# A change to a kernel

A Trainium2 kernel in Tile. Each change is traced through the code before it is run; then its result is given, and at the end why.

## The inputs

From the reference program:

~~~python
D_MODEL = 2048
BATCH = 1
SEQ = 512
DEPTH = 1
D_SSM = D_MODEL // 2
D_ATT = D_MODEL - D_SSM
SSM_HEADDIM = 64
SSM_HEADS = D_SSM // SSM_HEADDIM
SSM_GROUPS = 2
SSM_HPG = SSM_HEADS // SSM_GROUPS
SSM_STATE = 128
CONV_WIDTH = 4
CHUNK = 128
D_CONV = D_SSM + 2 * SSM_GROUPS * SSM_STATE
ATT_HEADDIM = 64
ATT_HEADS = D_ATT // ATT_HEADDIM
ATT_KV_HEADS = 2
ATT_QPK = ATT_HEADS // ATT_KV_HEADS
WINDOW = 128
D_KV = ATT_KV_HEADS * ATT_HEADDIM
PEER_HEADS = 8
PEER_KEYS = 128
PEER_EXPERTS = PEER_KEYS * PEER_KEYS
PEER_TOPK = 16
PEER_QDIM = 256
PEER_HALF = PEER_QDIM // 2
PEER_TOKEN_BLOCK = 128
N_MOD = 6
ALPHA = (2.0 * DEPTH) ** 0.25
BETA = (8.0 * DEPTH) ** -0.25
EPS = 1e-5
SPLIT_IDX = (D_SSM,
             D_SSM + D_CONV,
             D_SSM + D_CONV + SSM_HEADS,
             D_SSM + D_CONV + SSM_HEADS + D_ATT,
             D_SSM + D_CONV + SSM_HEADS + D_ATT + D_KV)
D_IN = SPLIT_IDX[-1] + D_KV
kernel_name = "hybrid_ssd_swa_peer_deepnorm_adaln"
~~~

The reference program's inputs, by name, type and shape:

~~~text
x: float32 [1, 512, 2048]
c: float32 [1, 2048]
w_ada: float32 [1, 2048, 12288]
b_ada: float32 [1, 12288]
w_in: float32 [1, 2048, 3856]
conv_w: float32 [1, 4, 1536]
conv_b: float32 [1, 1536]
dt_bias: float32 [1, 16]
a_log: float32 [1, 16]
d_skip: float32 [1, 16]
ssm_norm_g: float32 [1, 1024]
attn_sinks: float32 [1, 16]
attn_norm_g: float32 [1, 1024]
w_out: float32 [1, 2048, 2048]
ln1_g: float32 [1, 2048]
ln1_b: float32 [1, 2048]
peer_w_q: float32 [1, 2048, 2048]
peer_sub_keys: float32 [1, 8, 2, 128, 128]
peer_u: float32 [1, 16384, 2048]
peer_v: float32 [1, 16384, 2048]
ln2_g: float32 [1, 2048]
ln2_b: float32 [1, 2048]
~~~

## The kernel

This version passes the check below. Parts that the changes do not touch are left out, as marked.

~~~python
import math
from contextlib import ExitStack
import numpy as np
import concourse.bass as bass
import concourse.tile as tile
from concourse import mybir
from concourse.masks import make_identity
F32 = mybir.dt.float32
F32R = mybir.dt.float32r
BF16 = mybir.dt.bfloat16
I32 = mybir.dt.int32
U32 = mybir.dt.uint32
AF = mybir.ActivationFunctionType
ALU = mybir.AluOpType
AX = mybir.AxisListType
PSUM = bass.MemoryType.PSUM
P = 128
S = 512
D = 2048
NK = D // P
NB = S // P
H = 16
ALPHA = 2.0 ** 0.25
EPS = 1e-5
NEG = -1.0e30
LOW = -3.0e38
GB = 1
T0 = GB * P
ND = NB - GB
NT = S - T0
U0 = 9
U1 = 112
C_C = 0
C_BADA = 16
C_CW = C_BADA + 64
C_CB = C_CW + 48
C_D = C_CB + 12
C_GS = C_D + 8
C_GA = C_GS + 8
C_L1G = C_GA + 8
C_L1B = C_L1G + 16
NCOL = C_L1B + 16
def make_plan():
    plan = [[] for _ in range(P)]
    def spread(kind, b, steps, t0, t1):
        done = 0
        for i in range(t0, t1):
            want = -(-steps * (i + 1 - t0) // (t1 - t0))
            plan[i].append((kind, b, want - done))
            done = want
# ... lines 51 to 60 left out
class Tags:
    def __init__(self, pool, default=2, **bufs):
        self.pool, self.default, self.bufs, self.alias = pool, default, bufs, {}
    def tile(self, shape, dt, name, tag):
        tag = self.alias.get(tag, tag)
        return self.pool.tile(shape, dt, name=name, tag=tag, bufs=self.bufs.get(tag, self.default))
def body(ctx, tc, I, out, dbg=None):
    nc = tc.nc
    V, A, G, T = nc.vector, nc.scalar, nc.gpsimd, nc.tensor
    def dump(name, ap):
        if dbg is not None and name in dbg:
            nc.sync.dma_start(dbg[name], ap)
    const = ctx.enter_context(tc.tile_pool(name="const", bufs=1))
    hp = ctx.enter_context(tc.tile_pool(name="hp", bufs=1))
    cols = const.tile([P, NCOL], F32, name="cols")
    nc.sync.dma_start(cols, I["cols"])
    smallr = const.tile([P, 48], F32, name="smallr")
    nc.scalar.dma_start(smallr, I["small"].to_broadcast([P, 48]))
    ident = const.tile([P, P], F32, name="ident")
    make_identity(nc, ident)
    ones = const.tile([P, P], F32, name="ones")
    G.memset(ones, 1.0)
    triu = const.tile([P, P], F32, name="triu")
    G.affine_select(triu, ones, pattern=[[1, P]], compare_op=ALU.is_ge, fill=0.0, base=0, channel_multiplier=-1)
    iota = const.tile([P, P], F32, name="iota")
    G.iota(iota, pattern=[[1, P]], base=0, channel_multiplier=0, allow_small_or_imprecise_dtypes=True)
    iotab = const.tile([P, P], BF16, name="iotab")
    V.tensor_copy(iotab, iota)
    shift1 = const.tile([P, 16], F32, name="shift1")
    scale1 = const.tile([P, 16], F32, name="scale1")
    shift2 = const.tile([P, 16], F32, name="shift2")
    scale2 = const.tile([P, 16], F32, name="scale2")
    cs = const.tile([P, 16], F32, name="cs")
# ... lines 94 to 99 left out
    ct_ = const.tile([P, 16], F32, name="ct_")
    ch = const.tile([P, 16], F32, name="ch")
    V.tensor_scalar(ch, cols[:, C_C:C_C + 16], 0.5, None, ALU.mult)
    A.activation(ct_, ch, AF.Tanh)
    V.scalar_tensor_tensor(cs, ct_, 1.0, ch, ALU.add, ALU.mult)
    def split(st, raw, shape, tag, gain=None):
        hi = st.tile(shape, F32R, name="hi", tag=tag + "hi")
        lo = st.tile(shape, F32R, name="lo", tag=tag + "lo")
        return hi, lo, split_into(hi, lo, raw, gain)
    def split_into(hi, lo, raw, gain=None):
        if gain is None:
            A.copy(hi, raw)
            return V.tensor_tensor(lo, raw, hi.bitcast(F32), ALU.subtract)
        else:
            A.activation(hi, raw, AF.Copy, scale=gain)
            return V.scalar_tensor_tensor(lo, raw, gain, hi.bitcast(F32), ALU.mult, ALU.subtract)
    def mm3(ps, lh, ll, rh, rl, start, stop):
        T.matmul(ps, lh, rh, start=start, stop=False)
        T.matmul(ps, lh, rl, start=False, stop=False)
        T.matmul(ps, ll, rh, start=False, stop=stop)
    def rsq(pool, v, n, scale, tag):
        b = pool.tile([P, n], F32, name="rb", tag=tag + "b")
        t = pool.tile([P, n], F32, name="rt", tag=tag + "t")
        w = pool.tile([P, n], F32, name="rw", tag=tag + "w")
        V.tensor_scalar(b, v, scale, EPS, ALU.mult, ALU.add)
        A.sqrt(w, b)
        V.reciprocal(t, w)
        V.tensor_tensor(w, t, t, ALU.mult)
        V.tensor_tensor(w, w, b, ALU.mult)
        V.tensor_scalar(w, w, -0.5, 1.5, ALU.mult, ALU.add)
        V.tensor_tensor(t, t, w, ALU.mult)
        return t
    def ada(st, ps, ac, m, slot, dst, plus=None, pieces=((0, 1024), (1024, 1024))):
        for c0, w in pieces:
            n = 1024 // w
            acc = ac.tile([P, w], F32, name="acc", tag="ada")
            for k0 in range(0, 16, n):
                raw = st.tile([P, n, w], F32, name="wa", tag="raw" if (w == 512 and k0 // n % 2) else "rawa")
                nc.sync.dma_start(raw, I["w_ada"][k0 * P:(k0 + n) * P, m * D + c0:m * D + c0 + w].rearrange(
                    "(k p) c -> p k c", p=P))
                for kt in range(k0, k0 + n):
                    if kt == 0:
                        V.tensor_scalar(acc, raw[:, 0, :], cs[:, 0:1], None, ALU.mult)
                    else:
                        V.scalar_tensor_tensor(acc, raw[:, kt - k0, :], cs[:, kt:kt + 1], acc, ALU.mult, ALU.add)
                yield
            if plus is not None:
                pc = ps.tile([P, 512], F32, name="pc", tag="pc")
                for j in range(w // P):
                    T.matmul(pc[:, j:j + 1], acc[:, j * P:(j + 1) * P], ones[:, 0:1], start=True, stop=True)
                d0, dn = c0 // P, w // P
                V.scalar_tensor_tensor(dst[:, d0:d0 + dn], pc[:, :dn], plus,
                                       cols[:, C_BADA + slot * 16 + d0:C_BADA + slot * 16 + d0 + dn], ALU.add, ALU.add)
                continue
            for j in range(w // 512):
                osl = slice(c0 + j * 512, c0 + (j + 1) * 512)
                row = ac.tile([1, 512], F32, name="grow", tag="pre")
                nc.scalar.dma_start(row, I["bg"][slot:slot + 1, osl])
                pc = ps.tile([P, 512], F32, name="pc", tag="pc")
                T.matmul(pc[0:1, :], ones[:, 0:1], acc[:, j * 512:(j + 1) * 512], start=True, stop=True)
                V.tensor_tensor(row, pc[0:1, :], row, ALU.add)
                nc.scalar.dma_start(dst[:, osl], row)
    def run(gen):
        for _ in gen:
            pass
    def pump(gen, n):
        for _ in range(n):
            if next(gen, gen) is gen:
                return
    with ExitStack() as sa:
        st = sa.enter_context(tc.tile_pool(name="stA", bufs=2))
        mx = sa.enter_context(tc.tile_pool(name="mx", bufs=1))
        rt = Tags(sa.enter_context(tc.tile_pool(name="rt", bufs=2)), bT=1, cT=1, xdt=1, btok=1, cbm=1, hst=1, sc=1, sq=1, ada=1)
        ps = Tags(sa.enter_context(tc.tile_pool(name="psA", bufs=2, space=PSUM)), acc=3, m=4, pc=1)
        sst = Tags(st, raw=2, rawa=2)
        win = I["w_in"]
        hhi = hp.tile([P, NK, S], F32R, name="hhi", tag="ahi")
        hlo = hp.tile([P, NK, S], F32R, name="hlo", tag="alo")
        def ada1(q):
            piece = ((q * 512, 512),)
            yield from ada(sst, ps, rt, 1, 1, scale1, 1.0, piece)
            yield from ada(sst, ps, rt, 0, 0, shift1, 0.0, piece)
        def modulate(q):
            for k in range(q * 4, q * 4 + 4):
                xr = rt.tile([P, S], F32, name="xr", tag="t0")
                nc.scalar.dma_start(xr, I["xT"][:, k, :])
                V.tensor_scalar(xr, xr, scale1[:, k:k + 1], shift1[:, k:k + 1], ALU.mult, ALU.add)
                split_into(hhi[:, k, :], hlo[:, k, :], xr)
        def partgemm(src, ps_tile, k0, n):
            raw = sst.tile([P, n, P], F32, name="wi", tag="raw")
            nc.sync.dma_start(raw, src[:, k0:k0 + n, :])
            hi, lo, ins = split(sst, raw, [P, n, P], "w")
            for k in range(n):
                kk = k0 + k
                mm3(ps_tile, hi[:, k, :], lo[:, k, :], hhi[:, kk, :], hlo[:, kk, :], kk == 0, kk == NK - 1)
        def modrest():
            yield from ada(sst, ps, rt, 2, 0, g1s)
            yield from ada(sst, ps, rt, 3, 2, shift2, 0.0)
            yield from ada(sst, ps, rt, 4, 3, scale2, 1.0)
        rest = modrest()
        def colgemm(src, ps_tile, rate):
            for half in range(2):
                partgemm(src, ps_tile, half * 8, 8)
                pump(rest, rate)
        yssd = mx.tile([P, 8, S], F32, name="yssd")
        hcw = mx.tile([P, 60], F32, name="hcw")
        V.tensor_scalar(hcw, cols[:, C_CW:C_CW + 60], 0.5, None, ALU.mult)
        def conv_silu(ci, pst, dst):
            pre = rt.tile([P, S + 3], F32, name="pre", tag="pre")
            G.memset(pre[:, 0:3], 0.0)
            A.copy(pre[:, 3:], pst)
            u = rt.tile([P, S], F32, name="cu", tag="t0")
            V.tensor_scalar(u, pre[:, 0:S], hcw[:, ci * 4:ci * 4 + 1], hcw[:, 48 + ci:49 + ci], ALU.mult, ALU.add)
            for w in range(1, 4):
                V.scalar_tensor_tensor(u, pre[:, w:w + S], hcw[:, ci * 4 + w:ci * 4 + w + 1], u, ALU.mult, ALU.add)
            th = rt.tile([P, S], F32, name="th", tag="t1")
            A.activation(th, u, AF.Tanh)
            V.scalar_tensor_tensor(dst, th, 1.0, u, ALU.add, ALU.mult)
        gt_ = {}
        def group_tiles(g):
            gt_["bT"] = rt.tile([P, S], F32, name="bT", tag="bT")
            gt_["cT"] = rt.tile([P, S], F32, name="cT", tag="cT")
            return [gt_["bT"], gt_["cT"]] + [yssd[:, g * 4 + j, :] for j in range(4)]
        dsts = group_tiles(0)
        kT = mx.tile([P, P + S], F32, name="kT")
        G.memset(kT[:, :P], 0.0)
        run(ada1(0))
        modulate(0)
        wave = [ps.tile([P, 512], F32, name=f"pw{i}", tag="acc" if i < 3 else "m") for i in range(7)]
        for q in range(4):
            ahead = ada1(q + 1) if q < 3 else None
            for i in range(7):
                partgemm(win[i if i < 6 else 12], wave[i], q * 4, 4)
                if q < 3:
                    pump(ahead, 3)
                elif i < 6:
                    conv_silu(i, wave[i], dsts[i])
                else:
                    A.copy(kT[:, P:], wave[i])
            if q < 3:
                run(ahead)
                modulate(q + 1)
        vtok = mx.tile([P, NB, P], F32, name="vtok")
        dt = mx.tile([P, NB, H], F32, name="dt")
        pv = [ps.tile([P, 512], F32, name=f"pv{b}", tag="m") for b in range(NB)]
        for qd in range(4):
            raw = sst.tile([P, 4, 256], F32, name="wv", tag="raw")
            nc.sync.dma_start(raw, I["w_vdt"][:, qd * 4:qd * 4 + 4, :])
            hi, lo, ins = split(sst, raw, [P, 4, 256], "w")
            for b in range(NB):
                for k in range(4):
                    kk = qd * 4 + k
                    sl = slice(b * P, (b + 1) * P)
                    mm3(pv[b][:, :256], hhi[:, kk, sl], hlo[:, kk, sl], hi[:, k, :], lo[:, k, :], kk == 0, kk == NK - 1)
        for b in range(NB):
            A.copy(vtok[:, b, :], pv[b][:, :P])
            V.tensor_tensor(dt[:, b, :], pv[b][:, P:P + H], smallr[:, 0:H], ALU.add)
        sp = [mx.tile([P, NB, H], F32, name=f"sp{i}") for i in range(4)]
        V.tensor_scalar(sp[0], dt, -1.0, None, ALU.mult)
        V.tensor_tensor(sp[0], sp[0], dt, ALU.min)
        A.activation(sp[0], sp[0], AF.Exp)
        V.tensor_scalar(sp[1], sp[0], 2.0, None, ALU.add)
        V.reciprocal(sp[1], sp[1])
        V.tensor_tensor(sp[0], sp[0], sp[1], ALU.mult)
        V.tensor_tensor(sp[1], sp[0], sp[0], ALU.mult)
        V.tensor_scalar(sp[2], sp[1], 2.0 / 17, 2.0 / 15, ALU.mult, ALU.add)
        for n in (13, 11, 9, 7, 5, 3, 1):
            V.tensor_tensor(sp[2], sp[2], sp[1], ALU.mult)
            V.tensor_scalar(sp[2], sp[2], 2.0 / n, None, ALU.add)
        V.tensor_tensor(sp[2], sp[2], sp[0], ALU.mult)
        V.scalar_tensor_tensor(dt, dt, 0.0, sp[2], ALU.max, ALU.add)
        dump("dt", dt)
        an = mx.tile([P, H], F32, name="an")
        A.activation(an, smallr[:, H:2 * H], AF.Exp)
        da = mx.tile([P, NB, H], F32, name="da")
        V.scalar_tensor_tensor(da, dt, -1.0, an[:, None, :].to_broadcast([P, NB, H]), ALU.mult, ALU.mult)
        acol = mx.tile([P, NB, H], F32, name="acol")
        dte = mx.tile([P, NB, H], F32, name="dte")
        cd = mx.tile([P, NB, H], F32, name="cd")
        daf = da.rearrange("p c h -> p (c h)")
        pc = ps.tile([P, 512], F32, name="pc", tag="m")
        T.matmul(pc[:, 0:64], triu, daf, start=True, stop=True)
        T.matmul(pc[:, 64:128], ones, daf, start=True, stop=True)
        V.tensor_copy(acol.rearrange("p c h -> p (c h)"), pc[:, 0:64])
        V.tensor_copy(cd.rearrange("p c h -> p (c h)"), pc[:, 64:128])
        V.tensor_tensor(dte, cd, acol, ALU.subtract)
        A.activation(dte, dte, AF.Exp)
        A.activation(cd, cd, AF.Exp)
        pr = ps.tile([P, 512], F32, name="pr", tag="m")
        for b in range(NB):
            T.matmul(pr[:H, b * P:(b + 1) * P], da[:, b, :], triu, start=True, stop=True)
        asplit = mx.tile([P, S], F32R, name="asplit")
        pick = mx.tile([P, H], F32R, name="pick")
        V.tensor_tensor(pick, ident[:, 0:H], ident[:, 32:32 + H], ALU.add)
        V.tensor_copy(asplit[:48, :], ident[:48, 64:65].to_broadcast([48, S]))
        A.copy(asplit[:H, :], pr[:H, :])
        V.tensor_tensor(asplit[32:32 + H, :], pr[:H, :], asplit[:H, :].bitcast(F32), ALU.subtract)
        for g in range(2):
            xdt = rt.tile([P, NB, S], F32, name="xdt", tag="xdt")
            btok = rt.tile([P, NB, P], F32, name="btok", tag="btok")
            cbm = rt.tile([P, NB, P], F32, name="cbm", tag="cbm")
            hst = rt.tile([P, 3, S], F32, name="hst", tag="hst")
# ... lines 302 to 304 left out
            for i, dst in enumerate(dsts):
                if g == 1:
                    pa = ps.tile([P, 512], F32, name="pa", tag="acc")
                    colgemm(win[6 + i], pa, 3)
                    conv_silu(6 + i, pa, dst)
                if i == 0:
                    continue
                src = bT if i == 1 else dst
                pt = ps.tile([P, 512], F32, name="pt", tag="m")
                for b in range(NB):
                    T.transpose(pt[:, b * P:(b + 1) * P], src[:, b * P:(b + 1) * P], ident)
                if i == 1:
                    V.tensor_copy(btok.rearrange("p c n -> p (c n)"), pt)
                    pcb = ps.tile([P, 512], F32, name="pcb", tag="m")
                    for b in range(NB):
                        sl = slice(b * P, (b + 1) * P)
                        T.matmul(pcb[:, sl], bT[:, sl], cT[:, sl], start=True, stop=True)
                    V.tensor_tensor(cbm, pcb.rearrange("p (c l) -> p c l", l=P),
                                    triu[:, None, :].to_broadcast([P, NB, P]), ALU.mult)
                else:
                    hh = g * 8 + (i - 2) * 2
                    V.tensor_tensor(
                        xdt[:, :, (i - 2) * P:(i - 1) * P].rearrange("p c (r q) -> p c r q", q=64),
                        pt.rearrange("p (c r q) -> p c r q", r=2, q=64),
                        dt[:, :, hh:hh + 2].unsqueeze(3).to_broadcast([P, NB, 2, 64]), ALU.mult)
            for b in range(NB - 1):
                xd = rt.tile([P, S], F32, name="xd", tag="t0")
                V.tensor_tensor(xd.rearrange("p (r q) -> p r q", q=64), xdt[:, b, :].rearrange("p (r q) -> p r q", q=64),
                                dte[:, b, g * 8:g * 8 + 8].unsqueeze(2).to_broadcast([P, 8, 64]), ALU.mult)
                pst = ps.tile([P, 512], F32, name="pst", tag="m")
                T.matmul(pst, btok[:, b, :], xd, start=True, stop=True)
                if b == 0:
                    V.tensor_copy(hst[:, 0, :], pst)
                else:
                    hm = rt.tile([P, S], F32, name="hm", tag="t1")
                    V.tensor_tensor(hm.rearrange("p (r q) -> p r q", q=64),
                                    hst[:, b - 1, :].rearrange("p (r q) -> p r q", q=64),
                                    cd[:, b, g * 8:g * 8 + 8].unsqueeze(2).to_broadcast([P, 8, 64]), ALU.mult)
                    V.tensor_tensor(hst[:, b, :], pst, hm, ALU.add)
            for j in range(4):
                py = ps.tile([P, 512], F32, name="py", tag="m")
                for r in range(2):
                    h = g * 8 + j * 2 + r
                    pa = ps.tile([P, 512], F32, name="par", tag="m")
                    T.matmul(pa, pick[:48, h:h + 1].to_broadcast([48, P]), asplit[:48, :], start=True, stop=True)
                    e = rt.tile([P, S], F32, name="e", tag="e")
                    for b in range(NB):
                        sl = slice(b * P, (b + 1) * P)
                        V.tensor_scalar(e[:, sl], pa[:, sl], acol[:, b, h:h + 1], 0.0, ALU.subtract, ALU.min)
                    A.activation(e, e, AF.Exp)
                    ct = rt.tile([P, 3 * P], F32, name="ct", tag="ct")
                    A.activation(ct, pa[:, P:], AF.Exp)
                    V.tensor_tensor(e, e, cbm.rearrange("p c l -> p (c l)"), ALU.mult)
                    V.tensor_tensor(ct, ct, cT[:, P:], ALU.mult)
                    hs = slice((j * 2 + r) * 64, (j * 2 + r + 1) * 64)
                    for b in range(NB):
                        sl = slice(b * P, (b + 1) * P)
                        T.matmul(py[r * 64:(r + 1) * 64, sl], xdt[:, b, hs], e[:, sl], start=True, stop=b == 0)
                        if b > 0:
                            T.matmul(py[r * 64:(r + 1) * 64, sl], hst[:, b - 1, hs], ct[:, (b - 1) * P:b * P], start=False, stop=True)
                yv = yssd[:, g * 4 + j, :]
                V.scalar_tensor_tensor(yv, yv, cols[:, C_D + g * 4 + j:C_D + g * 4 + j + 1], py, ALU.mult, ALU.add)
        dump("yssd0", yssd)
        yatt = mx.tile([P, 8, S], F32, name="yatt")
        mask = mx.tile([P, 2, 256], F32, name="mask")
        mk1 = mask[:, 1, :]
        G.memset(mk1, 0.0)
        G.affine_select(mk1, mk1, pattern=[[-1, 256]], compare_op=ALU.is_ge, fill=NEG, base=P, channel_multiplier=1)
        G.affine_select(mk1, mk1, pattern=[[1, 256]], compare_op=ALU.is_ge, fill=NEG, base=-1, channel_multiplier=-1)
        G.affine_select(mask[:, 0, :], mk1, pattern=[[1, 256]], compare_op=ALU.is_ge, fill=NEG, base=-P, channel_multiplier=0)
        rsum = mx.tile([P, 8], F32, name="rsum")
        G.memset(rsum, 0.0)
        def square_sum(c, y):
            sq = rt.tile([P, S], F32, name="sq", tag="sq")
            A.activation(sq, y, AF.Square)
            pc = ps.tile([P, 512], F32, name="pq", tag="pc")
            for b in range(NB):
                T.matmul(pc[:, b:b + 1], sq[:, b * P:(b + 1) * P], ones[:, 0:1], start=True, stop=True)
            V.tensor_tensor(rsum[:, c:c + NB], rsum[:, c:c + NB], pc[:, 0:NB], ALU.add)
        for i in range(8):
            pa = ps.tile([P, 512], F32, name="pa", tag="acc")
            colgemm(win[13 + i], pa, 3)
            q = rt.tile([P, S], F32, name="q", tag="t1")
            A.copy(q, pa)
            sc = rt.tile([P, NB, 2, 256], F32, name="sc", tag="xdt" if i % 2 else "sc")
            for b0 in (0, 2):
                pS = [ps.tile([P, 512], F32, name=f"pS{r}", tag="m") for r in range(2)]
                for b in (b0, b0 + 1):
                    for r in range(2):
                        rs = slice(r * 64, (r + 1) * 64)
                        T.matmul(pS[r][:, (b - b0) * 256:(b - b0 + 1) * 256], q[rs, b * P:(b + 1) * P],
                                 kT[rs, b * P:b * P + 256], start=True, stop=True)
                mk = mask if b0 == 0 else mask[:, 1:2, :].to_broadcast([P, 2, 256])
                for r in range(2):
                    V.scalar_tensor_tensor(sc[:, b0:b0 + 2, r, :], pS[r].rearrange("p (b k) -> p b k", b=2), 0.125,
                                           mk, ALU.mult, ALU.add)
            mm = rt.tile([P, NB, 2], F32, name="mm", tag="mm")
            V.tensor_reduce(mm, sc, AX.X, ALU.max)
            snk = smallr[:, 2 * H + 2 * i:2 * H + 2 * i + 2][:, None, :].to_broadcast([P, NB, 2])
            V.tensor_tensor(mm, mm, snk, ALU.max)
            es = rt.tile([P, NB, 2], F32, name="es", tag="es")
            V.tensor_tensor(es, snk, mm, ALU.subtract)
            A.activation(es, es, AF.Exp)
            V.tensor_scalar(mm, mm, -1.0, None, ALU.mult)
            sm = rt.tile([P, NB, 2], F32, name="sm", tag="sm")
            for b in range(NB):
                for r in range(2):
                    A.activation(sc[:, b, r, :], sc[:, b, r, :], AF.Exp, bias=mm[:, b, r:r + 1],
                                 accum_out=sm[:, b, r:r + 1])
            V.tensor_tensor(sm, sm, es, ALU.add)
            V.reciprocal(sm, sm)
            po = ps.tile([P, 512], F32, name="po", tag="m")
            for b in range(NB):
                pp = ps.tile([P, 512], F32, name="pp", tag="m")
                for r in range(2):
                    V.tensor_scalar(sc[:, b, r, :], sc[:, b, r, :], sm[:, b, r:r + 1], None, ALU.mult)
                    for kb in range(2):
                        if b == 0 and kb == 0:
                            continue
                        T.transpose(pp[:, (r * 2 + kb) * P:(r * 2 + kb + 1) * P], sc[:, b, r, kb * P:(kb + 1) * P], ident)
                pT = rt.tile([P, 4, P], F32, name="pT", tag="e")
                if b == 0:
                    A.copy(pT[:, 1, :], pp[:, P:2 * P])
                    A.copy(pT[:, 3, :], pp[:, 3 * P:4 * P])
                else:
                    A.copy(pT.rearrange("p a l -> p (a l)"), pp)
                for r in range(2):
                    od = po[r * 64:(r + 1) * 64, b * P:(b + 1) * P]
                    vs = slice(r * 64, (r + 1) * 64)
                    if b > 0:
                        T.matmul(od, vtok[:, b - 1, vs], pT[:, r * 2, :], start=True, stop=False)
                    T.matmul(od, vtok[:, b, vs], pT[:, r * 2 + 1, :], start=b == 0, stop=True)
            V.tensor_copy(yatt[:, i, :], po)
            square_sum(4, yatt[:, i, :])
        dump("yatt", yatt)
        for i in range(8):
            pa = ps.tile([P, 512], F32, name="pa", tag="acc")
            colgemm(win[21 + i], pa, 3)
            zh = rt.tile([P, S], F32, name="zh", tag="t0")
            th = rt.tile([P, S], F32, name="zt", tag="t1")
            A.activation(zh, pa, AF.Copy, scale=0.5)
            A.activation(th, pa, AF.Tanh, scale=0.5)
            V.scalar_tensor_tensor(th, th, 1.0, zh, ALU.add, ALU.mult)
            V.tensor_tensor(yssd[:, i, :], yssd[:, i, :], th, ALU.mult)
            square_sum(0, yssd[:, i, :])
        run(rest)
        dump("yssd", yssd)
        rms = const.tile([P, 8], F32, name="rms")
        V.tensor_copy(rms, rsq(rt, rsum, 8, 1.0 / 1024, "q"))
        mhi = hp.tile([P, NK, S], F32R, name="mhi", tag="ahi")
        mlo = hp.tile([P, NK, S], F32R, name="mlo", tag="alo")
        for i in range(8):
            split_into(mhi[:, 8 + i, :], mlo[:, 8 + i, :], yatt[:, i, :], cols[:, C_GA + i:C_GA + i + 1])
        for i in range(8):
            split_into(mhi[:, i, :], mlo[:, i, :], yssd[:, i, :], cols[:, C_GS + i:C_GS + i + 1])
    st = Tags(ctx.enter_context(tc.tile_pool(name="st", bufs=2)), raw=3, whi=3, wlo=3)
    keep = ctx.enter_context(tc.tile_pool(name="keep", bufs=1))
    st.alias = {"rawa": "raw"}
    h2t = keep.tile([P, D], F32, name="h2t")
    gacc = keep.tile([P, D], F32, name="gacc")
    exi = keep.tile([P, P], I32, name="exi")
    adot = keep.tile([P, P], F32, name="adot")
    gw0 = keep.tile([P, P], F32, name="gw0")
    with ExitStack() as sb:
        xb = sb.enter_context(tc.tile_pool(name="xb", bufs=1))
        rt = Tags(sb.enter_context(tc.tile_pool(name="rtB", bufs=2)), t1=5)
        ps = Tags(sb.enter_context(tc.tile_pool(name="psB", bufs=2, space=PSUM)), acc=6, m=2)
        g1 = xb.tile([P, D], F32, name="g1")
        nc.scalar.dma_start(g1, g1s[0:1, :].to_broadcast([P, D]))
        xres = xb.tile([P, NB, D], F32, name="xres")
        for b in range(NB):
            nc.scalar.dma_start(xres[:, b, :], I["x"][b * P:(b + 1) * P, :])
        stats = xb.tile([P, NB, 4, 6], F32, name="stats")
        mv = xb.tile([P, NB, 2], F32, name="mv")
        gc = xb.tile([P, 16], F32, name="gc")
        bc = xb.tile([P, 16], F32, name="bc")
        V.tensor_tensor(gc, cols[:, C_L1G:C_L1G + 16], scale2, ALU.mult)
        V.tensor_tensor(bc, cols[:, C_L1B:C_L1B + 16], scale2, ALU.mult)
        V.tensor_tensor(bc, bc, shift2, ALU.add)
        h2hi, h2lo = mhi, mlo
        def norm1(b):
            V.bn_aggr(mv[:, b, :], stats[:, b, :, :])
            rs = rsq(rt, mv[:, b, 1:2], 1, 1.0, "l")
            sl = slice(b * P, (b + 1) * P)
            for q in range(4):
                xq = xres[:, b, q * 512:(q + 1) * 512]
                V.tensor_scalar(xq, xq, mv[:, b, 0:1], rs[:, 0:1], ALU.subtract, ALU.mult)
                pt = ps.tile([P, 512], F32, name="pt", tag="m")
                for k in range(4):
                    T.transpose(pt[:, k * P:(k + 1) * P], xres[:, b, (q * 4 + k) * P:(q * 4 + k + 1) * P], ident)
                hT = rt.tile([P, 4, P], F32, name="hT", tag="hT")
                for k in range(4):
                    kk = q * 4 + k
                    if k < 3:
                        A.activation(hT[:, k, :], pt[:, k * P:(k + 1) * P], AF.Identity,
                                     scale=gc[:, kk:kk + 1], bias=bc[:, kk:kk + 1])
                    else:
                        V.tensor_scalar(hT[:, k, :], pt[:, k * P:(k + 1) * P], gc[:, kk:kk + 1], bc[:, kk:kk + 1],
                                        ALU.mult, ALU.add)
                hi, lo = h2hi[:, q * 4:q * 4 + 4, sl], h2lo[:, q * 4:q * 4 + 4, sl]
                A.copy(hi, hT)
                G.tensor_tensor(lo, hT, hi.bitcast(F32), ALU.subtract)
                if b < GB:
                    pb = ps.tile([P, 512], F32, name="pb", tag="m")
                    for k in range(4):
                        T.transpose(pb[:, k * P:(k + 1) * P], hT[:, k, :], ident)
                    A.copy(h2t[:, q * 512:(q + 1) * 512], pb)
            nc.scalar.dma_start(xns[b], xres[:, b, :])
        for tbs, dc in [(t, d) for t in ((0, 1), (2, 3)) for d in range(4)]:
            dsl = slice(dc * 512, (dc + 1) * 512)
            t1 = {}
            for half in (1, 0):
                pa = {b: ps.tile([P, 512], F32, name=f"po{b}", tag="acc") for b in tbs}
                for q in range(2):
                    raw = st.tile([P, 4, 512], F32, name="wo", tag="raw")
                    nc.sync.dma_start(raw, I["w_out"][dc, half * 2 + q])
                    hl = [split(st, raw[:, 2 * n:2 * n + 2, :], [P, 2, 512], "w") for n in range(2)]
                    for b in tbs:
                        sl = slice(b * P, (b + 1) * P)
                        for k in range(4):
                            kk = half * 8 + q * 4 + k
                            hi, lo = hl[k // 2][:2]
                            mm3(pa[b], mhi[:, kk, sl], mlo[:, kk, sl], hi[:, k % 2, :], lo[:, k % 2, :],
                                q == 0 and k == 0, q == 1 and k == 3)
                for b in tbs:
                    if half == 1:
                        t1[b] = rt.tile([P, 512], F32, name="t1", tag="t1")
# ... lines 532 to 539 left out
    yg = Tags(ctx.enter_context(tc.tile_pool(name="yg", bufs=1)), row=3, gl=2)
    pending, count = [], [0]
    def consume(after):
        n, row = pending.pop(0)
# ... lines 544 to 554 left out
    def fetch(pace, after, lag):
# ... lines 556 to 563 left out
        row = yg.tile([P, D], F32, name="row", tag="row")
        G.tensor_copy(row[:, 0:1], pace)
        G.indirect_dma_start(out=row, out_offset=None, in_=I["u" if n < P else "v"],
                             in_offset=bass.IndirectOffsetOnAxis(ap=exi[:, n % P:n % P + 1], axis=0))
        pending.append((n, row))
    ps = Tags(ctx.enter_context(tc.tile_pool(name="psC", bufs=2, space=PSUM)), acc=6, m=2)
    ps.alias = {"pc": "m"}
    with ExitStack() as sc_:
        sel = sc_.enter_context(tc.tile_pool(name="sel", bufs=1))
        rt = Tags(sc_.enter_context(tc.tile_pool(name="rtC", bufs=2)), best=1, pos=1, gsm=1, pf=1, gq=1, oj=4,
                  qT=3, gb=1, tr0=1, tr1=1, tr2=1, gf0=1, gf1=1, gf2=1)
        rt.alias = {"ada": "gq", "pre": "qT", "oi": "qT", "keyT": "oj", "o1": "oj", "pu": "oj"}
        vals = sel.tile([P, NB, 16, 16], F32, name="vals")
        idx = sel.tile([P, NB, 16, 16], F32, name="idx")
        gate2 = ada(st, ps, rt, 5, 1, g2s)
        def colgemm2(src, ps_tile, c0):
            raw = st.tile([P, 16, P], F32, name="wu", tag="raw")
            nc.sync.dma_start(raw, src)
            for half in range(2):
                hi, lo, ins = split(st, raw[:, half * 8:half * 8 + 8, :], [P, 8, P], "w")
                for k in range(8):
                    kk = half * 8 + k
                    mm3(ps_tile, hi[:, k, :], lo[:, k, :], h2hi[:, kk, c0:], h2lo[:, kk, c0:], kk == 0, kk == NK - 1)
            return hi, lo, ins
        def top16(dv, di, src, n):
            s2 = rt.tile([P, 256], F32, name="s2", tag="s2")
            V.max(dv[:, 0:8], src)
            V.max_index(di[:, 0:8], dv[:, 0:8], src)
            V.match_replace(out=s2[:, :n], in_to_replace=dv[:, 0:8], in_values=src, imm_value=LOW)
            V.max(dv[:, 8:16], s2[:, :n])
            V.max_index(di[:, 8:16], dv[:, 8:16], s2[:, :n])
        lrow = []
        for n in range(2):
            r = yg.tile([P, D], F32, name="lrow", tag="row")
            nc.scalar.dma_start(r, I["rows"][n:n + 1, :].to_broadcast([P, D]))
            lrow.append(r)
        for b in range(NB):
            xr = yg.tile([P, D], F32, name="xr", tag="row")
# ... lines 602 to 605 left out
        for hc in range(16):
            pa = ps.tile([P, 512], F32, name="pa", tag="acc")
            colgemm2(I["w_q"][hc], pa, 0)
            pump(gate2, 2)
            keyT = rt.tile([P, P], F32, name="keyT", tag="keyT")
            nc.scalar.dma_start(keyT, I["keysT"][:, hc, :])
            qT = rt.tile([P, S], F32, name="qT", tag="qT")
            A.copy(qT, pa)
            pS = ps.tile([P, 512], F32, name="pS", tag="m")
            iu = rt.tile([P, NB, 16], U32, name="iu", tag="iu")
# ... lines 616 to 623 left out
        gw = sel.tile([P, NB, P], F32, name="gw")
        isel = sel.tile([P, NB, P], F32, name="isel")
        jsel = sel.tile([P, NB, P], F32, name="jsel")
        def second_topk(b):
            vv = vals[:, b, :, :].rearrange("p (h c) k -> p h c k", c=2)
            ii = idx[:, b, :, :].rearrange("p (h c) k -> p h c k", c=2)
            best = rt.tile([P, 8, 16], F32, name="best", tag="best")
            pos = rt.tile([P, 8, 16], U32, name="pos", tag="pos")
            for h in range(8):
                cand = rt.tile([P, 16, 16], F32, name="cand", tag="cand")
# ... lines 634 to 637 left out
            pu = rt.tile([P, 8, 16], U32, name="pu", tag="pu")
            pf = rt.tile([P, 8, 16], F32, name="pf", tag="pf")
            for which, (dst, op, arg) in enumerate(((isel, ALU.logical_shift_right, 4), (jsel, ALU.bitwise_and, 15))):
                V.tensor_scalar(pu, pos, arg, None, op)
                V.tensor_copy(pf, pu)
                for h in range(8):
                    eq = rt.tile([P, 16, 16], F32, name="eq", tag="cand")
# ... lines 645 to 655 left out
            sm = rt.tile([P, 8], F32, name="gsm", tag="gsm")
# ... lines 657 to 660 left out
        def build_g(b):
            tr = []
            for n, src in enumerate((isel, jsel, gw)):
                pt = ps.tile([P, 512], F32, name="ptg", tag="m")
                T.transpose(pt[:, :P], src[:, b, :], ident)
                t = rt.tile([P, P], F32, name=f"tr{n}", tag=f"tr{n}")
# ... lines 667 to 670 left out
            for n in range(3):
                gb = rt.tile([P, P], BF16, name="gb", tag="gb")
                gf = rt.tile([P, P], F32, name=f"gf{n}", tag=f"gf{n}")
# ... lines 674 to 679 left out
            def onehots(k):
                tsl = slice(k * 2, k * 2 + 2)
                oj = rt.tile([P, 2, P], BF16, name="oj", tag="oj")
                for tt in range(2):
                    G.tensor_scalar(oj[:, tt, :], iotab, jT[:, k * 2 + tt:k * 2 + tt + 1], None, ALU.is_equal)
                o1 = rt.tile([P, 2, P], BF16, name="o1", tag="o1")
                V.tensor_tensor(o1, iotab[:, None, :].to_broadcast([P, 2, P]),
                                iT[:, tsl].unsqueeze(2).to_broadcast([P, 2, P]), ALU.is_equal)
                oi = rt.tile([P, 2, 3, P], BF16, name="oi", tag="oi")
# ... lines 689 to 692 left out
            def gather(k, oj, oi, pg):
                for tt in range(2):
                    for n in range(3):
                        T.matmul(pg[:, (k % 2 * 2 + tt) * P:(k % 2 * 2 + tt + 1) * P], oj[:, tt, :], oi[:, tt, n, :],
                                 start=n == 0, stop=n == 2)
            def keep_g(k, pg):
                t4 = k // 2
                if t4 % 8 == 0:
                    gq[0] = rt.tile([P, P, 32], F32, name="gq", tag="gq")
                A.copy(gq[0][:, :, t4 % 8 * 4:t4 % 8 * 4 + 4], pg.rearrange("p (t i) -> p i t", t=4))
                if t4 % 8 == 7:
                    nc.scalar.dma_start(gds[(b - GB) * 4 + t4 // 8].rearrange("g j i t -> j g (i t)"),
                                        gq[0].rearrange("p (g i) t -> p g (i t)", i=4))
            hot, pgs = {}, {}
            for k in range(64 + 2):
                if k < 64:
                    hot[k] = onehots(k)
                if 0 <= k - 1 < 64:
                    if (k - 1) % 2 == 0:
                        pg = ps.tile([P, 512], F32, name="pg", tag="m")
# ... lines 713 to 717 left out
        def dense_u(i):
            pa = ps.tile([P, 512], F32, name="pa", tag="acc")
            hl = colgemm2(I["uT"][i], pa[:, :NT], T0)
            gl = yg.tile([P, NT], F32, name="gl", tag="gl")
            A.activation(gl, pa[:, :NT], AF.Gelu)
            nc.scalar.dma_start(gas[i], gl)
            return hl
# ... lines 725 to 736 left out
    with ExitStack() as sv:
        rt = Tags(sv.enter_context(tc.tile_pool(name="rtD", bufs=2)))
        wv = sv.enter_context(tc.tile_pool(name="wv", bufs=1))
        wp3 = wv.tile([P, 2, 4, NT], F32R, name="wp3")
        fst = wv.tile([P, NB, 4, 6], F32, name="fst")
        fmv = wv.tile([P, NB, 2], F32, name="fmv")
        slots = [wp3]
        def weights(gi):
            w = rt.tile([P, 4, NT], F32, name="w", tag="w")
            nc.scalar.dma_start(w, gas[gi * 4:gi * 4 + 4].rearrange("i j t -> j i t"))
            gt = rt.tile([P, NT // 32, 4, 32], F32, name="gt", tag="gt")
            nc.scalar.dma_start(gt.rearrange("p q i t -> p q (i t)"), gds[:, gi].rearrange("q j i t -> j q (i t)"))
            wr = w.rearrange("p i (q t) -> p q i t", t=32)
            for i in range(4):
                V.tensor_tensor(wr[:, :, i, :], wr[:, :, i, :], gt[:, :, i, :], ALU.mult)
            wp = slots[gi % 3]
            split_into(wp[:, 0], wp[:, 1], w)
            return wp
        def finish(b, y):
            V.bn_aggr(fmv[:, b, :], fst[:, b, :, :])
            q = rsq(rt, fmv[:, b, 1:2], 1, 1.0, "f")
            for hf in range(4):
                sl = slice(hf * 512, (hf + 1) * 512)
                V.scalar_tensor_tensor(y[:, sl], y[:, sl], fmv[:, b, 0:1], l2g[:, sl], ALU.subtract, ALU.mult)
                V.scalar_tensor_tensor(y[:, sl], y[:, sl], q[:, 0:1], l2b[:, sl], ALU.mult, ALU.add)
                eng = nc.sync if hf % 2 else nc.scalar
                eng.dma_start(out[b * P:(b + 1) * P, sl], y[:, sl])
        def big(src):
            r = yg.tile([P, D], F32, name="big", tag="row")
            nc.scalar.dma_start(r, src)
            return r
# ... lines 768 to 774 left out
        yacc = hp.tile([P, NB, D], F32, name="yacc", tag="ahi")
        l2g = yacc[:, ND, :]
        wpr = hp.tile([P, 2, 2, 4, NT], F32R, name="wpr", tag="alo")
# ... lines 778 to 781 left out
        for sg in range(16):
            last = sg == 15
            for dc in range(4):
                dsl = slice(dc * 512, (dc + 1) * 512)
                pa = [ps.tile([P, 512], F32, name=f"pv{b}", tag="acc") for b in range(ND)]
                for part in range(2):
                    gi = sg * 2 + part
                    raw = st.tile([P, 4, 512], F32, name="wvv", tag="raw")
# ... lines 790 to 803 left out
                for b in range(ND):
# ... lines 805 to 808 left out
                    if last:
                        t = rt.tile([P, 512], F32, name="tl", tag="lrow")
# ... lines 811 to 817 left out
                    if sg == 14:
                        r = rt.tile([P, 512], F32, name="rs", tag="lrow")
# ... lines 820 to 837 left out
    cs = np.ascontiguousarray
# ... lines 839 to 847 left out
    wi = np.concatenate([xbc[:, xo], k, q[:, perm], z], axis=1)
    wi = wi.reshape(NK, P, 29, P).transpose(2, 1, 0, 3)
# ... lines 850 to 852 left out
    cols = np.concatenate([
        colv(f("c")[0]), colv(ba[0]), colv(ba[1]), colv(ba[3]), colv(ba[4]), cw, colv(f("conv_b")[0][xo]),
        colv(np.repeat(f("d_skip")[0], 64)), colv(f("ssm_norm_g")[0]), colv(f("attn_norm_g")[0][perm]),
        colv(f("ln1_g")[0]), colv(f("ln1_b")[0])], axis=1)
# ... lines 857 to 881 left out
def kernel(**inputs):
# ... lines 883 to 886 left out
    aps = {n: nc.dram_tensor(n, t.shape, mybir.dt.from_np(t.dtype), kind="ExternalInput").ap()
           for n, t in arrays.items()}
    out = nc.dram_tensor("out", (S, D), F32, kind="ExternalOutput").ap()
# ... lines 890 to 895 left out
~~~

## The check

Each version is built for the chip and then run in the instruction-level simulator with its race detector on. The run must end, and the outputs must be finite and agree with the reference within bounds. A version can fail by a data race, a semaphore race, a deadlock, NaN or inf, wrong values, a read of memory that it has not written, or a refusal by the build. The simulator fills memory that was never written with NaN and refuses most reads of bytes that still belong to an earlier tile. Tile gives a tile its slot at its first write; tiles of one tag take their slots in the order in which the code first writes them, while other ready work may be reordered; a deadlock over slots is found when the kernel is built.

## Change 1, to the kernel above

~~~diff
--- before.py
+++ after.py
@@ -170,23 +170,46 @@
         st = sa.enter_context(tc.tile_pool(name="stA", bufs=2))
         mx = sa.enter_context(tc.tile_pool(name="mx", bufs=1))
         rt = Tags(sa.enter_context(tc.tile_pool(name="rt", bufs=2)), bT=1, cT=1, xdt=1, btok=1, cbm=1, hst=1, sc=1, sq=1, ada=1)
-        ps = Tags(sa.enter_context(tc.tile_pool(name="psA", bufs=2, space=PSUM)), acc=3, m=4, pc=1)
+        ps = Tags(sa.enter_context(tc.tile_pool(name="psA", bufs=2, space=PSUM)), acc=2, m=4, pc=1, pq=1)
         sst = Tags(st, raw=2, rawa=2)
         win = I["w_in"]
         hhi = hp.tile([P, NK, S], F32R, name="hhi", tag="ahi")
         hlo = hp.tile([P, NK, S], F32R, name="hlo", tag="alo")
+        turn = [0]
+        def early(m, slot, dst, plus, q):
+            acc = rt.tile([P, 512], F32, name="acc", tag="ada")
+            pc = ps.tile([P, 512], F32, name="pc", tag="pc")
+            for k0 in range(0, NK, 4):
+                pool, tag = ((rt, "xdt"), (rt, "sc"), (mx, "ya0"), (mx, "ya1"))[turn[0] % 4]
+                turn[0] += 1
+                raw = pool.tile([P, 4, 512], F32, name="wa", tag=tag)
+                nc.sync.dma_start(raw, I["w_ada"][k0 * P:(k0 + 4) * P, m * D + q * 512:m * D + (q + 1) * 512].rearrange(
+                    "(k p) c -> p k c", p=P))
+                for k in range(3):
+                    if k0 + k == 0:
+                        V.tensor_scalar(acc, raw[:, 0, :], cs[:, 0:1], None, ALU.mult)
+                    else:
+                        V.scalar_tensor_tensor(acc, raw[:, k, :], cs[:, k0 + k:k0 + k + 1], acc, ALU.mult, ALU.add)
+                T.matmul(pc[0:1, :], cs[:, k0 + 3:k0 + 4], raw[:, 3, :], start=k0 == 0, stop=k0 + 4 == NK)
+                yield
+            row = rt.tile([1, 512], F32, name="erow", tag="pre")
+            A.copy(row, pc[0:1, :])
+            for j in range(4):
+                T.matmul(pc[:, j:j + 1], acc[:, j * P:(j + 1) * P], ones[:, 0:1], start=True, stop=False)
+                T.matmul(pc[:, j:j + 1], row[:, j * P:(j + 1) * P], ones[0:1, 0:1], start=False, stop=True)
+            V.scalar_tensor_tensor(dst[:, q * 4:q * 4 + 4], pc[:, :4], plus,
+                                   cols[:, C_BADA + slot * 16 + q * 4:C_BADA + slot * 16 + q * 4 + 4], ALU.add, ALU.add)
         def ada1(q):
-            piece = ((q * 512, 512),)
-            yield from ada(sst, ps, rt, 1, 1, scale1, 1.0, piece)
-            yield from ada(sst, ps, rt, 0, 0, shift1, 0.0, piece)
+            yield from early(1, 1, scale1, 1.0, q)
+            yield from early(0, 0, shift1, 0.0, q)
         def modulate(q):
             for k in range(q * 4, q * 4 + 4):
                 xr = rt.tile([P, S], F32, name="xr", tag="t0")
                 nc.scalar.dma_start(xr, I["xT"][:, k, :])
-                V.tensor_scalar(xr, xr, scale1[:, k:k + 1], shift1[:, k:k + 1], ALU.mult, ALU.add)
+                A.activation(xr, xr, AF.Identity, scale=scale1[:, k:k + 1], bias=shift1[:, k:k + 1])
                 split_into(hhi[:, k, :], hlo[:, k, :], xr)
-        def partgemm(src, ps_tile, k0, n):
-            raw = sst.tile([P, n, P], F32, name="wi", tag="raw")
+        def partgemm(src, ps_tile, k0, n, tag="raw"):
+            raw = sst.tile([P, n, P], F32, name="wi", tag=tag)
             nc.sync.dma_start(raw, src[:, k0:k0 + n, :])
             hi, lo, ins = split(sst, raw, [P, n, P], "w")
             for k in range(n):
@@ -209,8 +232,8 @@
             G.memset(pre[:, 0:3], 0.0)
             A.copy(pre[:, 3:], pst)
             u = rt.tile([P, S], F32, name="cu", tag="t0")
-            V.tensor_scalar(u, pre[:, 0:S], hcw[:, ci * 4:ci * 4 + 1], hcw[:, 48 + ci:49 + ci], ALU.mult, ALU.add)
-            for w in range(1, 4):
+            A.activation(u, pst, AF.Identity, scale=hcw[:, ci * 4 + 3:ci * 4 + 4], bias=hcw[:, 48 + ci:49 + ci])
+            for w in range(3):
                 V.scalar_tensor_tensor(u, pre[:, w:w + S], hcw[:, ci * 4 + w:ci * 4 + w + 1], u, ALU.mult, ALU.add)
             th = rt.tile([P, S], F32, name="th", tag="t1")
             A.activation(th, u, AF.Tanh)
@@ -225,13 +248,13 @@
         G.memset(kT[:, :P], 0.0)
         run(ada1(0))
         modulate(0)
-        wave = [ps.tile([P, 512], F32, name=f"pw{i}", tag="acc" if i < 3 else "m") for i in range(7)]
+        wave = [ps.tile([P, 512], F32, name=f"pw{i}", tag=("acc", "acc", "m", "m", "m", "m", "pq")[i]) for i in range(7)]
         for q in range(4):
             ahead = ada1(q + 1) if q < 3 else None
             for i in range(7):
-                partgemm(win[i if i < 6 else 12], wave[i], q * 4, 4)
+                partgemm(win[i if i < 6 else 12], wave[i], q * 4, 4, ("raw", "rawa")[i % 2])
                 if q < 3:
-                    pump(ahead, 3)
+                    pump(ahead, 1)
                 elif i < 6:
                     conv_silu(i, wave[i], dsts[i])
                 else:
@@ -350,8 +373,8 @@
                     e = rt.tile([P, S], F32, name="e", tag="e")
                     for b in range(NB):
                         sl = slice(b * P, (b + 1) * P)
-                        V.tensor_scalar(e[:, sl], pa[:, sl], acol[:, b, h:h + 1], 0.0, ALU.subtract, ALU.min)
-                    A.activation(e, e, AF.Exp)
+                        A.activation(e[:, sl], pa[:, sl], AF.Relu, scale=-1.0, bias=acol[:, b, h:h + 1])
+                    A.activation(e, e, AF.Exp, scale=-1.0)
                     ct = rt.tile([P, 3 * P], F32, name="ct", tag="ct")
                     A.activation(ct, pa[:, P:], AF.Exp)
                     V.tensor_tensor(e, e, cbm.rearrange("p c l -> p (c l)"), ALU.mult)
@@ -365,7 +388,8 @@
                 yv = yssd[:, g * 4 + j, :]
                 V.scalar_tensor_tensor(yv, yv, cols[:, C_D + g * 4 + j:C_D + g * 4 + j + 1], py, ALU.mult, ALU.add)
         dump("yssd0", yssd)
-        yatt = mx.tile([P, 8, S], F32, name="yatt")
+        ya = [mx.tile([P, 4, S], F32, name=f"ya{i}", tag=f"ya{i}") for i in range(2)]
+        yatt = [ya[i // 4][:, i % 4, :] for i in range(8)]
         mask = mx.tile([P, 2, 256], F32, name="mask")
         mk1 = mask[:, 1, :]
         G.memset(mk1, 0.0)
@@ -377,7 +401,7 @@
         def square_sum(c, y):
             sq = rt.tile([P, S], F32, name="sq", tag="sq")
             A.activation(sq, y, AF.Square)
-            pc = ps.tile([P, 512], F32, name="pq", tag="pc")
+            pc = ps.tile([P, 512], F32, name="pq", tag="pq")
             for b in range(NB):
                 T.matmul(pc[:, b:b + 1], sq[:, b * P:(b + 1) * P], ones[:, 0:1], start=True, stop=True)
             V.tensor_tensor(rsum[:, c:c + NB], rsum[:, c:c + NB], pc[:, 0:NB], ALU.add)
@@ -434,9 +458,8 @@
                     if b > 0:
                         T.matmul(od, vtok[:, b - 1, vs], pT[:, r * 2, :], start=True, stop=False)
                     T.matmul(od, vtok[:, b, vs], pT[:, r * 2 + 1, :], start=b == 0, stop=True)
-            V.tensor_copy(yatt[:, i, :], po)
-            square_sum(4, yatt[:, i, :])
-        dump("yatt", yatt)
+            V.tensor_copy(yatt[i], po)
+            square_sum(4, yatt[i])
         for i in range(8):
             pa = ps.tile([P, 512], F32, name="pa", tag="acc")
             colgemm(win[21 + i], pa, 3)
@@ -454,7 +477,7 @@
         mhi = hp.tile([P, NK, S], F32R, name="mhi", tag="ahi")
         mlo = hp.tile([P, NK, S], F32R, name="mlo", tag="alo")
         for i in range(8):
-            split_into(mhi[:, 8 + i, :], mlo[:, 8 + i, :], yatt[:, i, :], cols[:, C_GA + i:C_GA + i + 1])
+            split_into(mhi[:, 8 + i, :], mlo[:, 8 + i, :], yatt[i], cols[:, C_GA + i:C_GA + i + 1])
         for i in range(8):
             split_into(mhi[:, i, :], mlo[:, i, :], yssd[:, i, :], cols[:, C_GS + i:C_GS + i + 1])
     st = Tags(ctx.enter_context(tc.tile_pool(name="st", bufs=2)), raw=3, whi=3, wlo=3)
~~~

### Trace

**1. The diff, hunk by hunk.**
- PSUM tags: `acc` goes from 3 to 2, and `pq=1` is added beside `m=4, pc=1`.
- `early`/`ada1`: new code. It uses `wa` tiles of [P,4,512] F32 in tags `xdt`, `sc`, `ya0`, `ya1`, `acc` in `ada`, `erow` in `pre`, and PSUM `pc`.
- `modulate`: the affine moves from VectorE to ScalarE, in place on `xr`.
- `partgemm`: takes a tag argument, `raw` or `rawa`.
- `conv_silu`: tap 3 now comes from `pst` on ScalarE, and the loop covers taps 0 to 2.
- `wave`: tags are acc, acc, m×4, pq; the pump count is 1.
- Decay `e`: the subtract/min becomes Relu, then Exp with scale -1.
- `yatt`: one tile becomes two (`ya0`, `ya1`) plus a list of eight views. `square_sum` moves to `pq`. A dump is removed.

**2. PSUM space.** 2+4+1+1 = 8 tiles of [P,512] F32, one 2 KiB bank each. That is exactly 8 banks. `psB` and `psC` are untouched.

**3. SBUF space.** `wa` is 4·512·4 = 8192 bytes per partition. `xdt` is [P,4,512], 8192 bytes; `sc` is 4·2·256·4 = 8192; each `ya` is 4·512·4 = 8192, and two equal the old `yatt` of 16384. The old `ada` with w=512 had n=2, so its `raw` was 4096 bytes; `wv` (4·256·4) still needs 4096 in `raw`, and the w=1024 pieces of `modrest` (n=1) still need 4096 in `rawa`. `erow` at 2048 fits under `pre` at 2060, and `acc` at 2048 under the 4096 of `ada`. No tag grows.

**4. Arithmetic of `early`.** For k0=0, kt 0, 1, 2 go into `acc`, started by the `tensor_scalar` that writes every column; kt 3 goes by `T.matmul(pc[0:1, :], cs[:, k0 + 3:k0 + 4], raw[:, 3, :], start=k0 == 0, ...)`. k0=4 adds 4, 5, 6 and 7; k0=12 adds 12, 13, 14 and 15, with stop at 16 == NK. All 16 rows are used once. Row 0 of `pc` holds the sum over partitions of kt 3, 7, 11, 15, indexed by column. `acc[:, j*P:(j+1)*P]` against ones sums over partitions and puts column j·128+p on partition p; `row[:, j*P:...]` ([1,128] stationary) times `ones[0:1, 0:1]` adds the same column's remainder. The slot arguments (1,1) and (0,0) and the plus values match the old calls. `dst[:, q*4:q*4+4]` matches d0 = q·512/128.

**5. Do the flags in `pc` spoil a sum?** The first chain holds its bank alone: each pc tile is the only tenant, with bufs 1. After `A.copy(row, pc[0:1, :])` the same tile is overwritten. For j=0, start=True clears the bank's bits and overwrites column 0; the K=1 matmul without start finds column 0's bit set and adds. For j=1 the start clears the bits again, but the Trainium skill's PSUM page states that only bits are cleared, not data, so column 0 keeps its finished sum. Each pair completes before the next start, since matmuls run in program order. The overwrite of row 0 after ScalarE's read is a WAR on one tile, which Tile orders.

**6. Could the K=1 and K=128 matmuls collide as row tiles in one bank?** The collision described concerns different row tiles, which run at once. K=128 occupies every row group, so it includes the group at row 0 that K=1 uses; the two are not disjoint tiles. `row` and `ones[0:1, 0:1]` both start at partition 0.

**7. Slot rotation.** `turn` gives #0 xdt, #1 sc, #2 ya0, #3 ya1, #4 xdt again; #4's DMA waits for #0's two VectorE readers' chain and PE reader. Eight tiles per `ada1`, four calls, 32 in all; the last is #31 in ya1. Real `xdt`, `ya` and `sc` tiles come later in code. Does any `wa` outlive that? The last generator is finished by `run(ahead)` at q=2, before the pv loop, so nothing in those tags follows. Generator trips: 8 yields; seven pumps take seven, and `run` takes the rest and the tail. Pump 5 runs the first `early`'s tail, then opens the second, whose `pc` waits for the first's final VectorE read. That read depends only on earlier work, so no cycle forms.

**8. `wave` slots.** Seven wave tiles hold acc×2, m×4, pq until q=3; `early` needs only `pc`. At q=3 `conv_silu(i)` frees 0 to 5 in order and `A.copy(kT[:, P:], wave[6])` frees pq. `pv` then takes four `m`; `square_sum` takes `pq` after wave[6]. `colgemm` uses one `acc` at a time, so two suffice. `modrest` uses `pc` alone, with less sharing than before.

**9. `rawa` for `wi`.** It has two slots, first writes alternate in code order, and each is freed by its split's reads. `ada` from `modrest` starts only at g=1.

**10. `modulate`.** `scale1[:, k:k+1]` and `shift1` for k in q·4..q·4+3 are written by the tails of `early(…, q)` before the call. ScalarE computes scale·in+bias, the same expression with legal [P,1] operands.

**11. `conv_silu`.** `pre[:, 3:3+S]` equals `pst`, so tap 3 is `pst`·hcw[ci·4+3] plus the bias at 48+ci. w = 0, 1, 2 read `pre[:, w:w+512]`, the last ending at 514 of 515 columns; columns 0 to 2 are memset. ScalarE may read PSUM, and both readers of `pst` are ScalarE.

**12. Decay.** Relu(-pa+acol) = max(acol−pa, 0); Exp(−that) = exp(min(pa−acol, 0)), the old value. Each of the four b slices writes its 128 columns of `e`, so the whole tile is written before Exp. `pa` is now read only by ScalarE there.

**13. `yatt` views.** i=0..3 map to ya0 rows 0..3, i=4..7 to ya1. Each is written by `V.tensor_copy(yatt[i], po)` before `square_sum(4, yatt[i])` and before the final `split_into`. No printed `yatt[:, i, :]` remains; the dump that used it is gone. Lines 302–304 are left out, so nothing rests on them.

**14. Weighing.** No fault was found. The riskiest new access is the reuse of the `pc` bank for columns right after its row chain, closed by the tile dependency on `A.copy(row, pc[0:1, :])` and by start=True on each column pair. Next is parking `wa` in ya0/ya1, closed by `run(ahead)`. Rounding changes are at fp32 level. The forecast is a pass.

Verdict before the run: it passes the check (chance of passing: 91 in 100).

### Result

The version passed the check.

## Why change 1 passed

A near version produced NaN or inf:

~~~text
NonfiniteError: dt.float32@par_2197_set+128:[[512, 128], [1, 128]]_acted has 25 nonfinite elements, 0.152587890625%
~~~

From that version to this one (the hunks that bear on the fault; 3 others are left out):

~~~diff
--- before.py
+++ after.py
@@ -307,6 +307,4 @@
         V.tensor_copy(cd.rearrange("p c h -> p (c h)"), pc[:, 64:128])
         V.tensor_tensor(dte, cd, acol, ALU.subtract)
-        nacol = mx.tile([P, NB, H], F32, name="nacol")
-        V.tensor_scalar(nacol, acol, -1.0, None, ALU.mult)
         A.activation(dte, dte, AF.Exp)
         A.activation(cd, cd, AF.Exp)
@@ -376,8 +374,9 @@
                     for b in range(NB):
                         sl = slice(b * P, (b + 1) * P)
-                        A.activation(e[:, sl], pa[:, sl], AF.Exp, bias=nacol[:, b, h:h + 1])
+                        A.activation(e[:, sl], pa[:, sl], AF.Relu, scale=-1.0, bias=acol[:, b, h:h + 1])
+                    A.activation(e, e, AF.Exp, scale=-1.0)
                     ct = rt.tile([P, 3 * P], F32, name="ct", tag="ct")
                     A.activation(ct, pa[:, P:], AF.Exp)
-                    V.scalar_tensor_tensor(e, e, 1.0, cbm.rearrange("p c l -> p (c l)"), ALU.min, ALU.mult)
+                    V.tensor_tensor(e, e, cbm.rearrange("p c l -> p (c l)"), ALU.mult)
                     V.tensor_tensor(ct, ct, cT[:, P:], ALU.mult)
                     hs = slice((j * 2 + r) * 64, (j * 2 + r + 1) * 64)
~~~

The easiest place to break is the decay tile `e`. For a column earlier than the partition's own position, `pa` minus `acol` is positive and can be large; `cbm`, masked by `triu`, zeroes those entries only afterwards. The line that keeps them finite is `A.activation(e[:, sl], pa[:, sl], AF.Relu, scale=-1.0, bias=acol[:, b, h:h + 1])`. It yields max(acol − pa, 0), so `A.activation(e, e, AF.Exp, scale=-1.0)` sees no positive exponent and returns at most about 1. This is the former subtract-and-min done before Exp.

The near version took Exp directly with `bias=nacol[:, b, h:h + 1]` and clamped later with `ALU.min` against 1.0. Its message names `par` at +128, 128 partitions by 128 columns: the b=1 slice of `pa`. The `ct` Exp reads 384 columns, so it does not fit. The count checks: 25 of 16384 is 0.152587890625%. Overflow to inf is the likely value, since the message says only nonfinite.

The deciding rule is the check's: a version fails by NaN or inf, and the message shows that this is reported on an activation's intermediate result, before a later instruction could bound it. The following min with 1.0 would probably have bounded those values before the multiply by `cbm`; what a chip would output is not run.

The trace in hindsight. The forecast was right. Step 12 decided it: the Relu form equals exp(min(pa − acol, 0)). It did not say that clamping before Exp prevents overflow, and step 14 named the `pc` bank reuse and the parked `wa` tiles as riskiest instead.

Step 7 is false where it says "#0's two VectorE readers' chain": `for k in range(3)` gives three VectorE readers, kt 0, 1 and 2, plus the PE reader of kt 3. The conclusion there is unaffected.

The pass settles, for the simulator, the `pc` column sums after the row chain, the rotation through `xdt`, `sc`, `ya0` and `ya1`, and the `acc`/`pq` slot order. Step 13 set the left-out lines aside without relying on them.

To carry over. When a decay's clamp moves between engines or across Exp, check that it still bounds the exponent before Exp, because under this check an intermediate inf fails even where a later min and mask would discard it.
